# A change to a kernel

A Trainium2 kernel in Tile for eight cores. Each change is traced through the code before it is run; then its result is given, and at the end why.

## The inputs

From the reference program:

~~~python
D_MODEL = 1024
BATCH = 1
SEQ = 1024
DEPTH = 1
GRID_W = 64
CTX_LEN = 256
D_MIX = D_MODEL
D_CONV = D_MIX // 2
CONV_HEADS = 8
CONV_HEAD_DIM = D_CONV // CONV_HEADS
D_CONV_H = (CONV_HEADS // 2) * CONV_HEAD_DIM
D_SSM = D_MIX - D_CONV
SSM_GROUP = 16
SSM_GROUPS = D_SSM // SSM_GROUP
SSM_STATE = 64
D_IN = 3 * D_CONV + D_SSM
D_FF = 2816
N_MOD = 9
EPS = 1e-6
DT_MIN = 1e-3
DT_MAX = 1e-1
kernel_name = "hymba_style_conv_s5_macaron_dit_block"
_drawn_inputs = setup_float32
def setup_float32(seed: int = 0) -> dict:
    key = jax.random.key(0)
    ks = iter(jax.random.split(key, 40))
    f32 = jnp.float32
    def nrm(shape, scale):
        return scale * jax.random.normal(next(ks), shape, f32)
    def gain(shape):
        return 1.0 + nrm(shape, 0.05)
    L = DEPTH
    G, P, H = SSM_GROUPS, SSM_STATE, SSM_GROUP
    return {
        'x': nrm((BATCH, SEQ, D_MODEL), 1.0),
        'c': nrm((BATCH, D_MODEL), 1.0),
        'ctx': nrm((BATCH, CTX_LEN, D_MODEL), 1.0),
        'c_ctx': nrm((D_MODEL,), 1.0),
        'w_ada': nrm((L, D_MODEL, N_MOD * D_MODEL), 0.5 * D_MODEL ** -0.5),
        'b_ada': nrm((L, N_MOD * D_MODEL), 0.02),
        'ffn1_g_pre': gain((L, D_MODEL)),
        'ffn1_g_post': gain((L, D_MODEL)),
        'ffn1_w_gu': nrm((L, D_MODEL, 2 * D_FF), D_MODEL ** -0.5),
        'ffn1_w_down': nrm((L, D_FF, D_MODEL), D_FF ** -0.5),
        'mix_g_pre': gain((L, D_MODEL)),
        'mix_g_post': gain((L, D_MODEL)),
        'w_in': nrm((L, D_MODEL, D_IN), D_MODEL ** -0.5),
        'conv_w': nrm((L, 3, D_CONV), 3 ** -0.5),
        'ssm_lam_re': -0.5 + nrm((L, 2, G, P), 0.01),
        'ssm_lam_im': math.pi * jnp.arange(P, dtype=f32) + nrm((L, 2, G, P), 0.01),
        'ssm_log_dt': jax.random.uniform(next(ks), (L, 2, G), f32, math.log(DT_MIN), math.log(DT_MAX)),
        'ssm_b_re': nrm((L, 2, G, P, H), H ** -0.5),
        'ssm_b_im': nrm((L, 2, G, P, H), H ** -0.5),
        'ssm_c_re': nrm((L, 2, G, H, P), 0.5),
        'ssm_c_im': nrm((L, 2, G, H, P), 0.5),
        'ssm_d': nrm((L, D_SSM), 0.5),
        'w_glu': nrm((L, D_SSM, D_SSM), D_SSM ** -0.5),
        'b_glu': nrm((L, D_SSM), 0.02),
        'w_out': nrm((L, D_MIX, D_MODEL), D_MIX ** -0.5),
        'ffn2_g_pre': gain((L, D_MODEL)),
        'ffn2_g_post': gain((L, D_MODEL)),
        'ffn2_w_gu': nrm((L, D_MODEL, 2 * D_FF), D_MODEL ** -0.5),
        'ffn2_w_down': nrm((L, D_FF, D_MODEL), D_FF ** -0.5),
    }
def setup_float32(seed=0):
    import zlib
    import numpy as np
    out = dict(_drawn_inputs(seed))
    spreads = {}
    factors = {'ctx': 173.64,
     'c_ctx': 41.032,
     'ffn1_g_pre': 4.784,
     'ffn1_g_post': 6.721,
     'mix_g_post': 3.53,
     'ssm_lam_re': 200.0,
     'b_glu': 55.137,
     'ffn2_g_pre': 5.712,
     'ffn2_g_post': 7.574,
     'w_glu': 2.683,
     'ssm_lam_im': 3.648,
     'ssm_log_dt': 4.189,
     'ssm_b_re': 4.015,
     'ssm_b_im': 3.853,
     'ssm_c_re': 4.018,
     'ssm_c_im': 4.025}
    for name, (base, spread) in spreads.items():
        noise = np.random.default_rng([zlib.crc32(name.encode()), seed]).standard_normal(out[name].shape)
        drawn = base * np.exp(spread * noise) if base else spread * noise
        out[name] = jnp.asarray(drawn.astype(out[name].dtype))
    for name, factor in factors.items():
        out[name] = (out[name] * factor).astype(out[name].dtype)
    return out
def setup_inputs():
    return {k: jnp.asarray(v).astype(jnp.bfloat16) for k, v in setup_float32(0).items()}
~~~

## The kernel

This version passes the check below. Parts that the changes do not touch are left out, as marked.

~~~python
import math
import concourse.bass as bass
from concourse import mybir
from concourse.libnrt import CoreAddress, get_dma_mask_from_physical, logical_to_physical_core_id
from concourse.replica_groups import get_hbm_peer
BF = mybir.dt.bfloat16
F32 = mybir.dt.float32
I32 = mybir.dt.int32
AF = mybir.ActivationFunctionType
ALU = mybir.AluOpType
POOL = mybir.EngineType.Pool
P = 128
GROUPS = [list(range(8))]
EPS = 1e-6
MAGIC = 12582912.0
TWO_PI = 2.0 * math.pi
SIN_SCALE = TWO_PI * (1.0 - 3e-7)
NX, NC = 128, 32
NT = NX + NC
FG = [(0, 2), (2, 5), (5, 8), (8, 11)]
def input_shard_spec():
    c8 = ("core_a", "core_b", "hbm")
# ... lines 23 to 37 left out
class Kernel:
    def __init__(self, tc, ins, outs, pool, psum):
        self.tc, self.nc, self.ins, self.out = tc, tc.nc, ins, outs[0]
        self.pool, self.psum = pool, psum
        self.flip = 0
    def sb(self, shape, dtype, name, tag=None, bufs=1):
        if tag is None:
            return self.pool.tile(shape, dtype, name=name)
        return self.pool.tile(shape, dtype, name=name, tag=tag, bufs=bufs)
    def ps(self, shape, dtype, tag):
        return self.psum.tile(shape, dtype, name="ps_" + tag, tag=tag)
    def exchange(self, out, src, kind, pattern):
        with self.tc.collective(replica_groups=GROUPS, shared_outs=[out], sems=1) as cc:
            inc = cc.remote_dma_broadcast_einops(out, src, remote_sem=cc.sems[0], **{kind: pattern})
            cc.wait_inc(cc.sems[0], inc, acquire=[out])
    def to_peer(self, pairs, stream):
        tc = self.tc
        with tc.collective(replica_groups=GROUPS, shared_outs=[o for o, _ in pairs], sems=len(pairs), stream=stream) as cc:
            for arm in tc.SwitchCoreId([POOL], n=128):
                peer = get_hbm_peer(arm.pa)
                for (o, src), sem in zip(pairs, cc.sems):
                    cc.remote_dma(o, src, remote_sem=sem, pid=peer.peer_pid, routing_id=peer.peer_routing_id, dma_engine_mask=peer.peer_dma_mask)
            for (o, _), sem in zip(pairs, cc.sems):
                cc.wait_inc(sem, 16, acquire=[o])
    def rsqrt(self, v, shape, name, out=None):
        nc = self.nc
        y = self.sb(shape, F32, name + "_y")[:]
        t = self.sb(shape, F32, name + "_t")[:]
        nc.vector.tensor_scalar(out=y.bitcast(I32), in0=v.bitcast(I32), scalar1=1, scalar2=None, op0=ALU.arith_shift_right)
        nc.vector.tensor_scalar(out=y.bitcast(I32), in0=y.bitcast(I32), scalar1=-1.0, scalar2=float(0x5F3759DF), op0=ALU.mult, op1=ALU.add)
        for _ in range(2):
            nc.vector.scalar_tensor_tensor(out=t, in0=y, scalar=-0.5, in1=y, op0=ALU.mult, op1=ALU.mult)
            nc.vector.tensor_tensor(out=t, in0=t, in1=v, op=ALU.mult)
            nc.vector.scalar_tensor_tensor(out=y, in0=t, scalar=1.5, in1=y, op0=ALU.add, op1=ALU.mult)
        return y
    def evac(self, out, in_):
        self.flip ^= 1
        if self.flip:
            self.nc.scalar.copy(out=out, in_=in_)
        else:
            self.nc.vector.tensor_copy(out=out, in_=in_)
    def rms_scale(self, out, sums):
        t = self.sb(list(out.shape), F32, "rms", "rms", 2)[:]
        self.nc.scalar.activation(out=t, in_=sums, func=AF.Sqrt, scale=1.0 / 1024.0, bias=self.eps[:])
        with self.nc.allow_low_precision(reason="the scale multiplies bf16 activations"):
            self.nc.vector.reciprocal(out=out, in_=t)
    def preload(self, func, after):
        t = self.sb([1, 1], F32, "preload", "preload", 2)
        self.nc.scalar.activation(out=t[:], in_=after, func=func, scale=0.0, bias=self.eps[0:1, :])
    def hold(self, tile_elem, after, engine=None):
        if after is not None:
            (engine or self.nc.gpsimd).tensor_copy(out=tile_elem, in_=after)
    def load_gu(self, name, h, i, after=None, engine=None):
        src = self.ins[name][0].rearrange("(k p) c -> p k c", p=P)
        a, b = FG[i]
        w = self.sb([P, 8, 2, 128 * (b - a)], BF, name + str(i), "gu%d" % i)
        self.hold(w[0:1, 0, 0, 0:1], after, engine)
        for j in range(2):
            self.nc.sync.dma_start(out=w[:, :, j, :], in_=src[:, :, bass.ds(h * 1408 + (j * 2816 + a * 128), 128 * (b - a))])
        return w
    def load_down(self, name):
        return [self.load_down_part(name, i) for i in range(2)]
    def load_down_part(self, name, i, after=None):
        src = self.ins[name][0].rearrange("(f p) c -> p f c", p=P)
        a, b = ((0, 6), (6, 11))[i]
        w = self.sb([P, b - a, 1024], BF, name + str(i), "wd%d" % i)
        self.hold(w[0:1, 0, 0:1], after)
        self.nc.sync.dma_start(out=w[:], in_=src[:, a:b, :])
        return w
# ... lines 107 to 109 left out
        def mm(p, i, f, gu, k, j):
            cs = slice((f - FG[i][0]) * 128, (f - FG[i][0]) * 128 + 128)
            nc.tensor.matmul(p[:], lhsT=wgu[i][:, k, gu, cs], rhs=rhs(k, j), start=k == 0, stop=k == 7)
        def finish(pg, pu, f, cols):
            m = cols.stop - cols.start
            sg = self.sb([P, 2 * NT], BF, "ffn_sg", "ffn_sg", 2)
            nc.scalar.activation(out=sg[:, 0:m], in_=pg[:], func=AF.Silu)
            nc.vector.tensor_tensor(out=act[:, f, cols], in0=sg[:, 0:m], in1=pu[:], op=ALU.mult)
        work = [(0, None, 0)] + [(0, f, 1) for f in range(*FG[0])] + [(i, f, None) for i in (1, 2, 3) for f in range(*FG[i])]
        for step, (i, f, j) in enumerate(work):
# ... lines 120 to 139 left out
    def down_t(self, act, cols, wd, j, tag="y"):
        py = self.ps([P, 2, cols.stop - cols.start], F32, tag)
        for i in range(2):
            d = 2 * j + i
            for f in range(11):
                w = wd[0][:, f] if f < 6 else wd[1][:, f - 6]
                self.nc.tensor.matmul(py[:, i, :], lhsT=w[:, d * 128 : (d + 1) * 128], rhs=act[:, f, cols], start=f == 0, stop=f == 10)
        return py
    def down(self, act, cols, wd, half, plus=None):
        py = self.ps([P, 512], F32, "y")
        for f in range(11):
            w = wd[0][:, f] if f < 6 else wd[1][:, f - 6]
            self.nc.tensor.matmul(py[:], lhsT=act[:, f, cols], rhs=w[:, half * 512 : half * 512 + 512], start=f == 0, stop=f == 10 and not plus)
        if plus:
            self.nc.tensor.matmul(py[:], lhsT=plus[0][:], rhs=plus[1], start=False, stop=True)
        return py
    def spread(self, col, name, tag):
        bc = self.sb([P, 8, P], BF, name, tag)
        self.nc.gpsimd.tensor_copy(out=bc[:], in_=col.unsqueeze(2).to_broadcast([P, 8, P]))
        return bc
    def row_sums(self, bc, ident, tag):
        halves = []
        for half in range(2):
            ps = self.ps([P, 4, P], F32, tag)
            for k in range(4):
                self.nc.tensor.matmul(ps[:, k, :], lhsT=bc[:, 4 * half + k, :], rhs=ident, start=True, stop=True)
            halves.append(ps)
        return halves
    def row_of(self, halves, name):
        o = self.sb([P, 1024], BF, name)
        for half, ps in enumerate(halves):
            self.nc.scalar.copy(out=o[:, 512 * half : 512 * half + 512], in_=ps[:].rearrange("p k d -> p (k d)"))
        return o
    def keep_warm(self, rhs, n):
        p = self.ps([P, rhs.shape[-1]], F32, "g")
        for i in range(n):
            self.nc.tensor.matmul(p[:], lhsT=self.ones[:], rhs=rhs, start=True, stop=True)
    def build(self):
        tc, nc, ins, sb = self.tc, self.nc, self.ins, self.sb
        V = nc.vector
# ... lines 180 to 182 left out
        ident = sb([P, P], BF, "ident")
        nc.gpsimd.memset(ident[:], 0.0)
        nc.gpsimd.affine_select(out=ident[:], in_=ident[:], pattern=[[-1, P]], base=0, channel_multiplier=1, compare_op=ALU.not_equal, fill=1.0)
        self.ident = ident[:]
# ... lines 187 to 190 left out
        self.eps = sb([P, 1], F32, "eps")
# ... lines 192 to 227 left out
        def load_rest():
            wgu1.extend(self.load_gu("ffn1_w_gu", hf, i) for i in (2, 3))
            for i, r in enumerate(("re", "im")):
                for d in range(2):
                    nc.sync.dma_start(out=braw[i][64 * d : 64 * d + 64, :, :], in_=ins["ssm_b_" + r][0, d].rearrange("g p h -> p g h"))
                nc.sync.dma_start(out=craw[i][:], in_=ins["ssm_c_" + r][0].rearrange("d g h p -> (g h) d p"))
            for g in (1, 2):
                nc.sync.dma_start(out=wada[:, g], in_=wa[:, :, bass.ds(pid * 384 + g * 3072, 384)])
            return self.load_down("ffn1_w_down")
        def ada_matmuls(g):
            pa = self.ps([P, 3, 2], F32, "m")
            for i in range(3):
                for k in range(8):
                    nc.tensor.matmul(pa[:, i, :], lhsT=wada[:, g, k, i * 128 : (i + 1) * 128], rhs=cs[:, k, :], start=k == 0, stop=k == 7)
            return pa
        def ada_send(pas):
            n = 6 * len(pas)
            ma = sb([P, n], F32, "ma%d" % n)
            for i, pa in enumerate(pas):
                V.tensor_copy(out=ma[:, 6 * i : 6 * i + 6], in_=pa[:].rearrange("p i w -> p (i w)"))
            mr = sb([P, 8, n], F32, "mr%d" % n)
            self.exchange(mr[:], ma[:], "repeat", "R p f -> S p R f")
            return mr
        def finish_ada(g, mr, i=0):
            md[g] = sb([P, 24, 2], F32, "md%d" % g)
            V.tensor_tensor(out=md[g][:].rearrange("p (r i) w -> p r i w", i=3), in0=mr[:, :, 6 * i : 6 * i + 6].rearrange("p r (i w) -> p r i w", w=2), in1=vT[:, g * 24 : g * 24 + 24].rearrange("p (r i) -> p r i", i=3).unsqueeze(3).to_broadcast([P, 8, 3, 2]), op=ALU.add)
        def pre_mods(g, w):
            gs = sb([P, 8], F32, "gs%d%d" % (g, w))
            V.scalar_tensor_tensor(out=gs[:], in0=md[g][:, 8:16, w], scalar=1.0, in1=gcols[2 * g], op0=ALU.add, op1=ALU.mult)
            sh = sb([P, 8], F32, "sh%d%d" % (g, w))
            V.tensor_copy(out=sh[:], in_=md[g][:, 0:8, w])
            return gs, sh
        def post_mods(g, w, scale):
            gp = sb([P, 8], F32, "gp%d%d" % (g, w))
            V.scalar_tensor_tensor(out=gp[:], in0=md[g][:, 16:24, w], scalar=scale, in1=gcols[2 * g + 1], op0=ALU.mult, op1=ALU.mult)
            return gp
        with tc.manual_schedule(engines={mybir.EngineType.PE, mybir.EngineType.DVE, mybir.EngineType.Activation, POOL}):
# ... lines 265 to 296 left out
            XT = sb([P, 8, 2, NT], BF, "XT", "XT")
            def transpose8(src, n, sink, tags="mm", warm=0):
                for half in range(2):
                    pt = self.ps([P, 4, P], BF, tags[half])
                    for k in range(4):
                        kk = half * 4 + k
                        nc.tensor.transpose(pt[:, k, 0:n], src[0:n, kk * 128 : (kk + 1) * 128], ident[0:n, 0:n])
                    if warm:
                        self.keep_warm(self.ones[:], warm)
                    sink(slice(half * 4, half * 4 + 4), pt)
# ... lines 307 to 315 left out
                def sink(k, p):
                    copy = nc.scalar.copy if eng[k.start // 4] == "a" else V.tensor_copy
                    if i < 2:
                        copy(out=XT[:, k, i, NC:NT], in_=p[:])
                    else:
                        copy(out=XT[:, k, :, 0:NC], in_=p[:, :, 0:64].rearrange("p k (j t) -> p k j t", j=2))
# ... lines 322 to 335 left out
            def load_win(sec, slot, after=None):
                w = sb([P, 6144 if slot else 4096], BF, "win%d" % sec, "gu%d" % slot)
                self.hold(w[0:1, 0:1], after)
                win[sec] = w[:, 0:4096].rearrange("p (k c) -> p k c", k=8)
                nc.sync.dma_start(out=win[sec], in_=wi[:, :, sec * 512 : sec * 512 + 512])
                return w
            xT = sb([P, 8, NT], BF, "xT")
            gp0, late = [], []
            def small_vectors():
                pt = self.ps([P, 60], BF, "m")
                nc.tensor.transpose(pt[:], st2[0:60, :], ident[0:60, 0:60])
                V.tensor_copy(out=s2T[:], in_=pt[:])
# ... lines 348 to 352 left out
            GP = sb([P, 8, NT], BF, "GP")
# ... lines 354 to 370 left out
            def load_wins():
                load_win(3, 0)
                for sec in (1, 2):
                    load_win(sec, sec, late[0][0:1, 0, 0:1])
            then[7].append(load_wins)
            then[10].insert(0, modulations)
            act = self.gate_up(lambda k, j: XT[:, k].rearrange("p j t -> p (j t)") if j is None else XT[:, k, j], NT, wgu1, then)
            (GS, SH), shs, (gs2x, sh2x) = mv["t"], mv["shs"], mv["2"]
            selB, selT = self.selB, self.selT
            snd1 = sb([P, 8, NT], BF, "snd1", "own")
            for j in range(4):
                py = self.down_t(act, slice(NT, 2 * NT), wd1, j)
                nc.scalar.copy(out=snd1[:, 2 * j : 2 * j + 2, :], in_=py[:])
                if j == 0:
                    transpose8(xo, 128, lambda k, p: self.evac(xT[:, k, NC:NT], p[:]))
                elif j == 1:
                    transpose8(cc, 32, lambda k, p: self.evac(xT[:, k, 0:NC], p[:, :, 0:32]))
                    bcs = [self.spread(g[:], n, t) for g, n, t in zip(mv["gp"], ("gp1bc", "gp2bc"), ("row_bc", "xo"))]
                part()
            for _ in params:
                pass
            rc1 = sb([P, 8, NT], BF, "rc1", "rc")
            xg = sb([P, 8, NT], BF, "xg", "y")
            nc.gpsimd.tensor_tensor(out=xg[:], in0=xT[:], in1=GS[:], op=ALU.mult)
            self.to_peer([(rc1[:], snd1[:])], "f1")
            sqx = sb([P, 8, NT], BF, "sqx", "h")
            nc.scalar.activation(out=sqx[:], in_=xT[:], func=AF.Square)
            w = load_win(0, 3, rc1[0:1, 0, 0:1])
            wglu = w[:, 4096:6144].rearrange("p (k c) -> p k c", k=4)
            nc.sync.dma_start(out=wglu, in_=ins["w_glu"][0].rearrange("(k p) c -> p k c", p=P))
            y1, sqy, sqz, xz = (sb([P, 8, NT], BF, n, "A", 4) for n in ("y1", "sqy", "sqz", "xz"))
            z = sb([P, 8, NT], BF, "z", "r_z")
            zg = sb([P, 8, NT], BF, "zg", "n_pr")
            R = sb([P, 2, 2, 80], BF, "R")
            dg = sb([80, 2, 80], BF, "dgr", "dgr", 2)
            sm = sb([80, 2, 8], F32, "sm")
            TH = (slice(0, 80), slice(80, 160))
            stp = [self.ps([P, 4], F32, "m") for _ in TH]
            bcp = [None, None]
            twos = sb([P, 1], BF, "twos")
            V.memset(twos[:], 2.0)
            def sums(t, col, src, ks):
                for k in ks:
                    nc.tensor.matmul(stp[t][0:80, col : col + 1], lhsT=src[:, k, TH[t]], rhs=twos[:] if col == 1 else self.ones[:, 0:1], start=k == 0, stop=k == 7)
            def all_sums(t):
                for col, src in enumerate((sqy, xz, sqz)):
                    sums(t, col, src, range(8))
            def finish_y(t, j, py):
                k, c = slice(2 * j, 2 * j + 2), TH[t]
                E = V if t and j == 3 else nc.gpsimd
                V.tensor_tensor(out=y1[:, k, c], in0=rc1[:, k, c], in1=py[:], op=ALU.add)
                nc.scalar.activation(out=sqy[:, k, c], in_=y1[:, k, c], func=AF.Square)
                V.tensor_tensor(out=z[:, k, c], in0=y1[:, k, c], in1=GP[:, k, c], op=ALU.mult)
                nc.scalar.activation(out=sqz[:, k, c], in_=z[:, k, c], func=AF.Square)
                V.tensor_tensor(out=xz[:, k, c], in0=z[:, k, c], in1=xT[:, k, c], op=ALU.mult)
                E.tensor_tensor(out=zg[:, k, c], in0=z[:, k, c], in1=GS[:, k, c], op=ALU.mult)
            def inv_sqrt(t, i, src):
                q = sm[:, t, 2 + i : 3 + i]
                if i == 0:
                    V.tensor_copy(out=sm[:, t, 4:7], in_=stp[t][0:80, 1:4])
                nc.scalar.activation(out=q, in_=src, func=AF.Sqrt, scale=1.0 / 1024.0, bias=self.eps[0:80])
                V.reciprocal(out=sm[:, t, i : i + 1], in_=q)
                d = sb([80, 80], BF, "dgr", "dgr", 2)
                V.tensor_scalar(out=d[:], in0=ident[0:80, 0:80], scalar1=sm[:, t, i : i + 1], scalar2=None, op0=ALU.mult)
                return d
            def spread_scale(t, i, d):
                if i == 0:
                    bcp[t] = self.ps([P, 2, 80], F32, "g")
                nc.tensor.matmul(bcp[t][:, i, :], lhsT=self.ones[0:80, :], rhs=d[:], start=True, stop=True)
                nc.scalar.copy(out=R[:, t, i, :], in_=bcp[t][:, i, :])
            def second_sum(t):
                V.tensor_scalar(out=sm[:, t, 7:8], in0=sm[:, t, 5:6], scalar1=sm[:, t, 0:1], scalar2=sm[:, t, 4:5], op0=ALU.mult, op1=ALU.add)
                V.tensor_scalar(out=sm[:, t, 7:8], in0=sm[:, t, 7:8], scalar1=sm[:, t, 0:1], scalar2=sm[:, t, 6:7], op0=ALU.mult, op1=ALU.add)
                return sm[:, t, 7:8]
            def bc(t, i, n):
                return R[:, t, i].unsqueeze(1).to_broadcast([P, n, 80])
            def scaled_residual(t, j):
                k, c = slice(4 * j, 4 * j + 4), TH[t]
                V.tensor_tensor(out=zg[:, k, c], in0=zg[:, k, c], in1=bc(t, 0, 4), op=ALU.mult)
                V.tensor_tensor(out=zg[:, k, c], in0=zg[:, k, c], in1=xg[:, k, c], op=ALU.add)
            def down_own(t, j):
                return self.down_t(act, TH[t], wd1, j, "yu"[j % 2])
            def project_u(pu, t, js):
                for i in js:
                    for k in range(8):
                        nc.tensor.matmul(pu[:, i, :], lhsT=win[3][:, k, 128 * i : 128 * i + 128], rhs=zg[:, k, TH[t]], start=k == 0, stop=k == 7)
            sndu = sb([P, 8, NT // 2], BF, "sndu", "snd", 2)
            def split_u(t, pu):
                tmp = sb([P, 4, 80], BF, "utmp", "rot", 8)
                V.tensor_tensor(out=tmp[:], in0=pu[:], in1=bc(t, 1, 4), op=ALU.mult)
                for b in range(2):
                    for q in range(2):
                        (nc.gpsimd if b and q else V).tensor_tensor(out=sndu[64 * q : 64 * q + 64, b::2, 40 * t : 40 * t + 40], in0=tmp[64 * b : 64 * b + 64, :, q::2], in1=ush[64 * b : 64 * b + 64, :, 40 * t : 40 * t + 40], op=ALU.add)
            py = [down_own(0, j) for j in range(3)]
            pu3 = self.ps([P, 4, 2], F32, "g")
            for i in range(4):
                for k in range(8):
                    nc.tensor.matmul(pu3[:, i, :], lhsT=win[3][:, k, 128 * i : 128 * i + 128], rhs=shs[:, k, :], start=k == 0, stop=k == 7)
            ushc = sb([P, 4, 2], BF, "ushc")
            nc.scalar.copy(out=ushc[:], in_=pu3[:])
            for t in range(2):
                sums(t, 3, sqx, range(8))
            finish_y(0, 0, py[0])
            py.append(down_own(0, 3))
            for j in range(1, 4):
                finish_y(0, j, py[j])
            ush = sb([P, 4, 80], BF, "ush")
            nc.gpsimd.tensor_copy(out=ush[:, :, 0:16], in_=ushc[:, :, 0:1].to_broadcast([P, 4, 16]))
            nc.gpsimd.tensor_copy(out=ush[:, :, 16:80], in_=ushc[:, :, 1:2].to_broadcast([P, 4, 64]))
            p1 = down_own(1, 0)
            all_sums(0)
            d = inv_sqrt(0, 0, stp[0][0:80, 0:1])
            finish_y(1, 0, p1)
            p1 = down_own(1, 1)
            spread_scale(0, 0, d)
            total = second_sum(0)
            finish_y(1, 1, p1)
            d = inv_sqrt(0, 1, total)
            p1 = down_own(1, 2)
            spread_scale(0, 1, d)
            scaled_residual(0, 0)
            finish_y(1, 2, p1)
            p1 = down_own(1, 3)
            scaled_residual(0, 1)
            finish_y(1, 3, p1)
            x1 = xT
            def residual(t, c):
                nc.gpsimd.tensor_tensor(out=z[:, :, c], in0=z[:, :, c], in1=R[:, t, 0, c.start - 80 * t :].unsqueeze(1).to_broadcast([P, 8, c.stop - c.start]), op=ALU.mult)
                nc.gpsimd.tensor_tensor(out=x1[:, :, c], in0=x1[:, :, c], in1=z[:, :, c], op=ALU.add)
            pu = [self.ps([P, 4, 80], F32, "y") for _ in TH]
            all_sums(1)
            project_u(pu[0], 0, (0, 1))
            d = inv_sqrt(1, 0, stp[1][0:80, 0:1])
            spread_scale(1, 0, d)
            project_u(pu[0], 0, (2, 3))
            total = second_sum(1)
            scaled_residual(1, 0)
            d = inv_sqrt(1, 1, total)
            scaled_residual(1, 1)
            pm = self.within_chunk(0)
            spread_scale(1, 1, d)
            residual(0, slice(NC, 80))
            split_u(0, pu[0])
            project_u(pu[1], 1, range(4))
            split_u(1, pu[1])
            self.chunk_matrix(pm, 0)
            wd2 = [self.load_down_part("ffn2_w_down", 0)]
            rcvu = sb([P, 8, NT // 2], BF, "rcvu", "rcv", 1)
            self.exchange(rcvu[:], sndu[:], "rearrange", "R p S f -> S p R f")
            residual(1, slice(80, NT))
            pm = self.within_chunk(1)
            self.chunk_matrix(pm, 1)
            gp1row = self.row_of(self.row_sums(bcs[0], ident[:], "u"), "gp1row")
            h = sb([P, 8, NT], BF, "h")
            for t, c in ((0, slice(NC, 80)), (1, slice(80, NT))):
                V.tensor_tensor(out=h[:, :, c], in0=zg[:, :, c], in1=R[:, t, 1, c.start - 80 * t :].unsqueeze(1).to_broadcast([P, 8, c.stop - c.start]), op=ALU.mult)
                V.tensor_tensor(out=h[:, :, c], in0=h[:, :, c], in1=SH[:, :, c], op=ALU.add)
            def w_in_conv(sec, name, tag="y"):
                pc = self.ps([P, 4, NX], F32, tag)
                for a in range(4):
                    for k in range(8):
                        c0 = a * 128
                        nc.tensor.matmul(pc[:, a, :], lhsT=win[sec][:, k, c0 : c0 + 128], rhs=h[:, k, NC:NT], start=k == 0, stop=k == 7)
                o = sb([P, 4, NX], BF, name, "rc" if name == "vv" else name, 1)
                nc.scalar.copy(out=o[:], in_=pc[:])
                return o
            wout = sb([P, 8, 1024], BF, "wout", "wada")
# ... lines 538 to 542 left out
            for j in range(2):
# ... lines 544 to 547 left out
                pr = pu[:].rearrange("p i (r c) -> p i r c", c=20)
                g = slice(2 * j, 2 * j + 2)
                nc.scalar.copy(out=Uf[:, g, 0:32].rearrange("p i (r c) -> p i r c", c=4), in_=pr[:, :, :, 0:4])
                V.tensor_copy(out=Uf[:, g, 32:160].rearrange("p i (r c) -> p i r c", c=16), in_=pr[:, :, :, 4:20])
            vs = [self.state_inputs(Uf, j) for j in range(2)]
# ... lines 553 to 559 left out
            gs1 = [self.scan(t01, 1, 0), self.scan(t11, 1, 1)]
            st1 = self.unrotate(gs1, 1, V)
            sndc = sb([64, 8, NX], BF, "sndc", "snd", 2)
            for b in range(2):
                sl = slice(64 * b, 64 * b + 64)
                V.tensor_tensor(out=sndc[:, b::2, :], in0=cg[sl], in1=vv[sl], op=ALU.mult)
            rcvc = sb([64, 18, 64], BF, "rcvc")
            nc.gpsimd.memset(rcvc[:, 0:18:17], 0.0)
            self.exchange(rcvc[:, 1:17].rearrange("p (r a) t -> p r (a t)", r=8), sndc[:], "rearrange", "R p S f -> S p R f")
            x1t = sb([P, 1024], BF, "x1t", "own")
            for half in range(2):
                pt = self.ps([P, 4, P], BF, "m")
                for k in range(4):
                    nc.tensor.transpose(pt[:, k, :], x1[:, 4 * half + k, NC:NT], ident[:])
                nc.scalar.copy(out=x1t[:, 512 * half : 512 * half + 512], in_=pt[:].rearrange("p k d -> p (k d)"))
            bg = w_in_conv(0, "bg", "m")
            yg = sb([P, 4, 128], BF, "ge_y")
            self.readout(Uf, st0, yg, 0)
            self.readout(Uf, st1, yg, 1)
            sndy = sb([P, 8, NX // 2], BF, "sndy", "snd", 2)
            sy = sndy[:].rearrange("p s (c t) -> p t (s c)", t=4)
            for th in range(2):
                pt = self.ps([P, 2, 128], F32, "u")
                for t in range(2):
                    for g in range(4):
                        nc.tensor.matmul(pt[:, t, :], lhsT=selT[:, 2 * th + t, g].rearrange("p q c -> p (q c)"), rhs=yg[:, g, :], start=g == 0, stop=g == 3)
                (V.tensor_copy if th else nc.scalar.copy)(out=sy[:, 2 * th : 2 * th + 2, :], in_=pt[:])
            rcvy = sb([P, 8, NX // 2], BF, "rcvy", "rcv", 1)
            self.exchange(rcvy[:], sndy[:], "rearrange", "R p S f -> S p R f")
            mixr = sb([P, 8, NX], BF, "mixr", "mix", 2)
            mixv = sb([P, 8, NX], BF, "mixv", "mix", 2)
            bgl = sb([P, 4], F32, "bgl")
            V.tensor_scalar(out=bgl[:], in0=s2T[:, 16:20], scalar1=0.5, scalar2=None, op0=ALU.mult)
            sndv = sb([64, 8, NX], BF, "sndv", "snd", 2)
            dg = self.dg
            for half in range(2):
                pc = self.ps([64, 8, 64], F32, "g")
                r0 = 1 + 8 * half
                nc.tensor.matmul(pc[:], lhsT=dg[:, 0, :], rhs=rcvc[:, r0 : r0 + 8, :], start=True, stop=False)
                nc.tensor.matmul(pc[:, :, 1:64], lhsT=dg[:, 1, :], rhs=rcvc[:, r0 : r0 + 8, 0:63], start=False, stop=False)
                nc.tensor.matmul(pc[:, :, 0:63], lhsT=dg[:, 2, :], rhs=rcvc[:, r0 : r0 + 8, 1:64], start=False, stop=False)
                nc.tensor.matmul(pc[:], lhsT=dg[:, 3, :], rhs=rcvc[:, r0 - 1 : r0 + 7, :], start=False, stop=False)
                nc.tensor.matmul(pc[:], lhsT=dg[:, 4, :], rhs=rcvc[:, r0 + 1 : r0 + 9, :], start=False, stop=True)
                if half == 1:
                    for q in range(2):
                        for b in range(2):
                            (nc.scalar.copy if b else V.tensor_copy)(out=mixr[64 * b : 64 * b + 64, 4:8, 64 * q : 64 * q + 64], in_=rcvy[64 * q : 64 * q + 64, b::2])
                (V.tensor_copy if half else nc.scalar.copy)(out=sndv[:, 4 * half : 4 * half + 4, :], in_=pc[:].rearrange("p (s a) t -> p s (a t)", a=2))
            rcvv = sb([64, 8, NX], BF, "rcvv")
            self.exchange(rcvv[:], sndv[:], "rearrange", "R p S f -> S p R f")
            wgu2.append(self.load_gu("ffn2_w_gu", hf, 1, rcvv[0:1, 0, 0:1]))
            wd2.append(self.load_down_part("ffn2_w_down", 1, rcvv[0:1, 0, 0:1]))
            po = [self.ps([P, 256], F32, t) for t in "yymm"]
            sg = sb([P, 4, P], BF, "sig", "A", 4)
            for m in range(4):
                pz = self.ps([P, P], F32, ("g", "u")[m % 2])
                for k in range(4):
                    nc.tensor.matmul(pz[:], lhsT=wglu[:, k, m * 128 : (m + 1) * 128], rhs=mixr[:, 4 + k, :], start=k == 0, stop=k == 3)
                nc.scalar.activation(out=sg[:, m, :], in_=pz[:], func=AF.Tanh, bias=bgl[:, m : m + 1])
                V.scalar_tensor_tensor(out=mixv[:, 4 + m].rearrange("p (t q) -> p q t", q=2), in0=sg[:, m].rearrange("p (q t) -> p q t", q=2), scalar=1.0, in1=mixr[:, 4 + m].rearrange("p (q t) -> p q t", q=2), op0=ALU.add, op1=ALU.mult)
            for b in range(2):
                V.tensor_copy(out=mixr[64 * b : 64 * b + 64, 0:4], in_=rcvv[:, b::2])
            V.tensor_tensor(out=mixv[:, 0:4, :], in0=mixr[:, 0:4, :], in1=bg[:], op=ALU.mult)
            self.preload(AF.Sqrt, sg[0:1, 3, 0:1])
            tiny = [sb([P, 1], F32, "m2_t%d" % i)[:] for i in range(8)]
            x1sq = sb([P, 1024], BF, "x1sq", "A", 4)
# ... lines 626 to 637 left out
            def x1z(a, b):
                c = slice(256 * a, 256 * b)
                V.scalar_tensor_tensor(out=junk()[:, 0 : 256 * (b - a)], in0=z[:, c], scalar=2.0, in1=x1t[:, c], op0=ALU.mult, op1=ALU.mult, accum_out=st[:, 1, a : a + 1])
            def zz(a, b):
                nc.scalar.activation(out=junk()[:, 0 : 256 * (b - a)], in_=z[:, 256 * a : 256 * b], func=AF.Square, accum_out=st[:, 2, a : a + 1])
            def yy(i):
                nc.scalar.activation(out=junk()[:, 0:256], in_=po[i][:], func=AF.Square, accum_out=st[:, 0, i : i + 1])
            def scaled(i):
                V.tensor_tensor(out=z[:, qs[i]], in0=po[i][:], in1=gp1row[:, qs[i]], op=ALU.mult)
# ... lines 647 to 694 left out
        for half in range(2):
# ... lines 696 to 735 left out
    def ssm_decay(self, vT, pdt):
        nc, sb = self.nc, self.sb
        G = nc.gpsimd
# ... lines 739 to 751 left out
    def ssm_params(self, ident, vT, s2T, braw, craw):
        nc, sb = self.nc, self.sb
        V = nc.vector
        def tt(o, a, b, op):
            V.tensor_tensor(out=o, in0=a, in1=b, op=op)
        def ts(o, a, s1, s2, o0, o1):
            V.tensor_scalar(out=o, in0=a, scalar1=s1, scalar2=s2, op0=o0, op1=o1) if s2 is not None else V.tensor_scalar(out=o, in0=a, scalar1=s1, scalar2=None, op0=o0)
# ... lines 759 to 767 left out
        self.skip = sb([P, 4, P], BF, "skip")
        for g in range(4):
            nc.gpsimd.tensor_scalar(out=self.skip[:, g, :], in0=ident[:], scalar1=s2T[:, 24 + g : 25 + g], scalar2=None, op0=ALU.mult)
        dg = self.dg = sb([64, 5, 64], BF, "dg")
        cw = sb([64, 5], F32, "cw")
        mh = s2T[0:64, 23:24]
        V.tensor_copy(out=cw[:, 0:1], in_=s2T[0:64, 21:22])
        V.tensor_scalar(out=cw[:, 1:3], in0=s2T[0:64, 20:23:2], scalar1=mh, scalar2=None, op0=ALU.mult)
        V.tensor_tensor(out=cw[:, 3:5], in0=s2T[0:64, 20:23:2], in1=cw[:, 1:3], op=ALU.subtract)
# ... lines 777 to 781 left out
        a, b, mag = self.a, self.b, self.mag
        def frac(dst, src, add, scratch=None):
            t = scratch if scratch is not None else sb(list(dst.shape), F32, "fr%d" % self.nfr, "fr%d" % dst.shape[-1], 1)
            self.nfr += 1
            if add:
                ts(dst, src, add, None, ALU.add, None)
            elif dst is not src:
                V.tensor_copy(out=dst, in_=src)
            ts(t[:], dst, MAGIC, None, ALU.add, None)
            ts(t[:], t[:], MAGIC, None, ALU.subtract, None)
            tt(dst, dst, t[:], ALU.subtract)
# ... lines 793 to 817 left out
        self.Z = sb([P, 4, 240], BF, "Zr"), sb([P, 4, 240], BF, "Zi")
        W = self.W = [sb([P, 4, 17, 16], BF, "W%d" % i) for i in range(2)]
# ... lines 820 to 822 left out
        V.tensor_copy(out=p8[:], in_=fs[:, :, 10])
# ... lines 824 to 838 left out
        V.scalar_tensor_tensor(out=t0[:], in0=mag[:, :, 9], scalar=1.0, in1=tanh_a[:], op0=ALU.add, op1=ALU.mult)
        tt(t0[:], t0[:], cs[:, :, 9], ALU.mult)
        V.scalar_tensor_tensor(out=t1[:], in0=sh2[:], scalar=-2.0, in1=sh2[:], op0=ALU.mult, op1=ALU.mult)
        tt(re1[:], t0[:], t1[:], ALU.add)
        V.tensor_copy(out=im1[:], in_=Li[:, :, 9])
# ... lines 844 to 847 left out
        V.reciprocal(out=den[:], in_=den[:])
# ... lines 849 to 867 left out
        C = []
# ... lines 869 to 874 left out
        def products(lre, lim, x, y, nm):
            bl = lambda t: t.unsqueeze(3).to_broadcast([P, 4, 9, 16])
            bx = lambda t: t[:].unsqueeze(2).to_broadcast([P, 4, 9, 16])
            q = [sb([P, 4, 9, 16], F32, "cm_%s%d" % (nm, i), "A", 4) for i in range(4)]
            for i, (l, v) in enumerate(((lre, x), (lim, y), (lim, x), (lre, y))):
                if i == 2 and nm == "c":
                    yield
                V.tensor_tensor(out=q[i][:], in0=bl(l), in1=bx(v), op=ALU.mult)
            return q
        yield
        F, B = slice(0, 64), slice(64, 128)
# ... lines 886 to 888 left out
        for i in range(2):
            bl = sb([P, 4, 9, 16], BF, "BQ%d" % i, ("rcv", "cg")[i])
            V.tensor_tensor(out=bl[:], in0=q[2 * i][:], in1=q[2 * i + 1][:], op=ALU.add if i else ALU.subtract)
            bls.append(bl)
        for z, src in zip(self.Z, (Br, Bi)):
            nc.gpsimd.tensor_copy(out=z[:, :, 112:128], in_=src[:])
        yield
        yield
        self.BL = []
        for i, bl in enumerate(bls):
            pt = self.ps([P, 2, 4, P], BF, "m")
            o = sb([P, 4, P], BF, "BLT%d" % i)
            for d in range(2):
                for g in range(4):
                    nc.tensor.transpose(pt[:, d, g, :], bl[:, g, 1 - d : 9 - d].rearrange("p s h -> p (s h)"), ident[:])
            for d in range(2):
                nc.scalar.copy(out=o[:, :, 64 * d : 64 * d + 64], in_=pt[:, d, :, 64 * d : 64 * d + 64])
            self.BL.append(o)
            yield
        q = yield from products(Lr[:, :, 0:9], Li[:, :, 0:9], C[0], C[1], "c")
        yield
        fl = lambda t: t.rearrange("p g n h -> p g (n h)")
        for r, o in ((F, 8), (B, 0)):
            V.tensor_tensor(out=W[0][r, :, o : o + 9], in0=q[0][r], in1=q[1][r], op=ALU.subtract)
            V.scalar_tensor_tensor(out=fl(W[1][r, :, o : o + 9]), in0=fl(q[2][r]), scalar=-1.0, in1=fl(q[3][r]), op0=ALU.mult, op1=ALU.subtract)
        self.W = W
        yield
    def within_chunk(self, half):
        Zr, Zi = self.Z
        pm = self.ps([P, 2, P], F32, "g")
        for gg in range(2):
            g = 2 * half + gg
            for s in range(8):
                for i, (z, w) in enumerate(((Zr, self.W[0]), (Zi, self.W[1]))):
                    self.nc.tensor.matmul(pm[:, gg, :], lhsT=z[:, g, 112 - 16 * s : 240 - 16 * s], rhs=w[:, g, 8 - s : 16 - s, :].rearrange("p t h -> p (t h)"), start=s == 0 and i == 0, stop=False)
            self.nc.tensor.matmul(pm[:, gg, :], lhsT=self.ident, rhs=self.skip[:, g, :], start=False, stop=True)
        return pm
    def chunk_matrix(self, pm, half):
        if half == 0:
            self.M = self.sb([P, 4, P], BF, "Mx")
        self.nc.scalar.copy(out=self.M[:, 2 * half : 2 * half + 2, :], in_=pm[:])
    def state_inputs(self, Uf, j):
        nc, sb = self.nc, self.sb
        v = []
        for i, tag in enumerate(("g", "u")):
            p = self.ps([P, 2, 160], F32, tag)
            for gg in range(2):
                g = 2 * j + gg
                nc.tensor.matmul(p[0:64, gg, :], lhsT=self.BL[i][:, g, 0:64], rhs=Uf[:, g, :], start=True, stop=True)
                for c in (slice(0, 32), slice(32, 160)):
                    nc.tensor.matmul(p[64:128, gg, c], lhsT=self.BL[i][:, g, 64:128], rhs=Uf[:, g, c][:, ::-1], start=True, stop=True)
            o = sb([P, 2, 160], BF, "v%d%d" % (i, j))
            nc.scalar.copy(out=o[:], in_=p[:])
            v.append(o)
        return v
    def rotate(self, v, j, i, E):
        gs = slice(2 * j, 2 * j + 2)
        ta, tb = (self.sb([P, 2, 160], BF, "rot%d%d%s" % (i, j, n), "rot", 8) for n in "ab")
        E.tensor_tensor(out=ta[:], in0=v[i][:], in1=self.cosT[:, gs], op=ALU.mult)
        E.tensor_tensor(out=tb[:], in0=v[1 - i][:], in1=(self.nsinT if i else self.sinT)[:, gs], op=ALU.mult)
        E.tensor_tensor(out=ta[:], in0=ta[:], in1=tb[:], op=ALU.add)
        return ta
    def scan(self, t, j, i):
        g = self.sb([P, 2, 160], BF, "gs%d%d" % (i, j))
        fl = lambda x: x.rearrange("p g n -> p (g n)")
        self.nc.vector.tensor_tensor_scan(out=fl(g[:]), data0=fl(self.rho[:, 2 * j : 2 * j + 2]), data1=fl(t[:]), initial=0.0, op0=ALU.mult, op1=ALU.add)
        return g
    def unrotate(self, gs, j, E):
        p = self.sb([P, 4, 2, 128], BF, "prd%d" % j, ("n_pr", "r_z")[j])
        gr, gi = (g[:, :, 31:159] for g in gs)
        co, si, ns = (t[:, 2 * j : 2 * j + 2, 31:159] for t in (self.cosT, self.sinT, self.nsinT))
        for i, (a, b) in enumerate(((gr, co), (gi, ns), (gr, si), (gi, co))):
            E.tensor_tensor(out=p[:, i], in0=a, in1=b, op=ALU.mult)
        return p
    def readout(self, Uf, st, yg, j):
        nc = self.nc
        py = self.ps([P, 2, 128], F32, "y")
        for gg in range(2):
            g = 2 * j + gg
            nc.tensor.matmul(py[:, gg, :], lhsT=self.M[:, g, :], rhs=Uf[:, g, 32:160], start=True, stop=False)
            for i in range(4):
                w = self.W[i // 2]
                nc.tensor.matmul(py[:, gg, :], lhsT=w[:, g, 9:17].rearrange("p t h -> p (t h)"), rhs=st[:, i, gg, :], start=False, stop=False)
                nc.tensor.matmul(py[:, gg, :], lhsT=w[:, g, 0:8].rearrange("p t h -> p (t h)"), rhs=st[:, i, gg, ::-1], start=False, stop=i == 3)
        nc.scalar.activation(out=yg[:, 2 * j : 2 * j + 2, :], in_=py[:], func=AF.Gelu_apprx_tanh)
def kernel(tc, ins, outs):
    with tc.tile_pool(name="sb", bufs=1) as pool, tc.tile_pool(name="ps", bufs=2, space=bass.MemoryType.PSUM) as psum:
        with tc.manual_schedule(engines={mybir.EngineType.SP}):
            Kernel(tc, ins, outs, pool, psum).build()
~~~

## The check

Each version is built for the chip and then run in the instruction-level simulator with its race detector on. The run must end, and the outputs must be finite and agree with the reference within bounds. A version can fail by a data race, a semaphore race, a deadlock, NaN or inf, wrong values, a read of memory that it has not written, or a refusal by the build. The simulator fills memory that was never written with NaN and refuses most reads of bytes that still belong to an earlier tile. Tile gives a tile its slot at its first write; tiles of one tag take their slots in the order in which the code first writes them, while other ready work may be reordered; a deadlock over slots is found when the kernel is built.

## Change 1, to the kernel above

~~~diff
--- before.py
+++ after.py
@@ -402,7 +402,6 @@
             z = sb([P, 8, NT], BF, "z", "r_z")
             zg = sb([P, 8, NT], BF, "zg", "n_pr")
             R = sb([P, 2, 2, 80], BF, "R")
-            dg = sb([80, 2, 80], BF, "dgr", "dgr", 2)
             sm = sb([80, 2, 8], F32, "sm")
             TH = (slice(0, 80), slice(80, 160))
             stp = [self.ps([P, 4], F32, "m") for _ in TH]
@@ -424,12 +423,14 @@
                 nc.scalar.activation(out=sqz[:, k, c], in_=z[:, k, c], func=AF.Square)
                 V.tensor_tensor(out=xz[:, k, c], in0=z[:, k, c], in1=xT[:, k, c], op=ALU.mult)
                 E.tensor_tensor(out=zg[:, k, c], in0=z[:, k, c], in1=GS[:, k, c], op=ALU.mult)
-            def inv_sqrt(t, i, src):
-                q = sm[:, t, 2 + i : 3 + i]
-                if i == 0:
-                    V.tensor_copy(out=sm[:, t, 4:7], in_=stp[t][0:80, 1:4])
-                nc.scalar.activation(out=q, in_=src, func=AF.Sqrt, scale=1.0 / 1024.0, bias=self.eps[0:80])
-                V.reciprocal(out=sm[:, t, i : i + 1], in_=q)
+            def inv_sqrt(t, i, src, step):
+                if step == 0:
+                    q = sm[:, t, 2 + i : 3 + i]
+                    nc.scalar.activation(out=q, in_=src, func=AF.Sqrt, scale=1.0 / 1024.0, bias=self.eps[0:80])
+                    if i == 0:
+                        V.tensor_copy(out=sm[:, t, 4:7], in_=stp[t][0:80, 1:4])
+                    return q
+                V.reciprocal(out=sm[:, t, i : i + 1], in_=src)
                 d = sb([80, 80], BF, "dgr", "dgr", 2)
                 V.tensor_scalar(out=d[:], in0=ident[0:80, 0:80], scalar1=sm[:, t, i : i + 1], scalar2=None, op0=ALU.mult)
                 return d
@@ -461,55 +462,60 @@
                 for b in range(2):
                     for q in range(2):
                         (nc.gpsimd if b and q else V).tensor_tensor(out=sndu[64 * q : 64 * q + 64, b::2, 40 * t : 40 * t + 40], in0=tmp[64 * b : 64 * b + 64, :, q::2], in1=ush[64 * b : 64 * b + 64, :, 40 * t : 40 * t + 40], op=ALU.add)
-            py = [down_own(0, j) for j in range(3)]
+            py = [down_own(0, j) for j in range(4)]
+            for j in range(4):
+                finish_y(0, j, py[j])
+            p1 = down_own(1, 0)
             pu3 = self.ps([P, 4, 2], F32, "g")
             for i in range(4):
                 for k in range(8):
                     nc.tensor.matmul(pu3[:, i, :], lhsT=win[3][:, k, 128 * i : 128 * i + 128], rhs=shs[:, k, :], start=k == 0, stop=k == 7)
             ushc = sb([P, 4, 2], BF, "ushc")
             nc.scalar.copy(out=ushc[:], in_=pu3[:])
-            for t in range(2):
-                sums(t, 3, sqx, range(8))
-            finish_y(0, 0, py[0])
-            py.append(down_own(0, 3))
-            for j in range(1, 4):
-                finish_y(0, j, py[j])
             ush = sb([P, 4, 80], BF, "ush")
             nc.gpsimd.tensor_copy(out=ush[:, :, 0:16], in_=ushc[:, :, 0:1].to_broadcast([P, 4, 16]))
             nc.gpsimd.tensor_copy(out=ush[:, :, 16:80], in_=ushc[:, :, 1:2].to_broadcast([P, 4, 64]))
-            p1 = down_own(1, 0)
-            all_sums(0)
-            d = inv_sqrt(0, 0, stp[0][0:80, 0:1])
+            sums(0, 3, sqx, range(8))
             finish_y(1, 0, p1)
             p1 = down_own(1, 1)
+            all_sums(0)
+            d = inv_sqrt(0, 0, stp[0][0:80, 0:1], 0)
+            finish_y(1, 1, p1)
+            p1 = down_own(1, 2)
+            sums(1, 3, sqx, range(8))
+            d = inv_sqrt(0, 0, d, 1)
+            finish_y(1, 2, p1)
+            p1 = down_own(1, 3)
             spread_scale(0, 0, d)
             total = second_sum(0)
-            finish_y(1, 1, p1)
-            d = inv_sqrt(0, 1, total)
-            p1 = down_own(1, 2)
-            spread_scale(0, 1, d)
-            scaled_residual(0, 0)
-            finish_y(1, 2, p1)
-            p1 = down_own(1, 3)
-            scaled_residual(0, 1)
             finish_y(1, 3, p1)
             x1 = xT
             def residual(t, c):
                 nc.gpsimd.tensor_tensor(out=z[:, :, c], in0=z[:, :, c], in1=R[:, t, 0, c.start - 80 * t :].unsqueeze(1).to_broadcast([P, 8, c.stop - c.start]), op=ALU.mult)
                 nc.gpsimd.tensor_tensor(out=x1[:, :, c], in0=x1[:, :, c], in1=z[:, :, c], op=ALU.add)
             pu = [self.ps([P, 4, 80], F32, "y") for _ in TH]
+            pm = self.ps([P, 2, P], F32, "g")
+            self.within_chunk(pm, 0)
+            d0 = inv_sqrt(0, 1, total, 0)
             all_sums(1)
+            scaled_residual(0, 0)
+            d1 = inv_sqrt(1, 0, stp[1][0:80, 0:1], 0)
+            scaled_residual(0, 1)
+            d1 = inv_sqrt(1, 0, d1, 1)
+            total = second_sum(1)
+            d0 = inv_sqrt(0, 1, d0, 1)
+            residual(0, slice(NC, 80))
             project_u(pu[0], 0, (0, 1))
-            d = inv_sqrt(1, 0, stp[1][0:80, 0:1])
-            spread_scale(1, 0, d)
+            spread_scale(1, 0, d1)
+            spread_scale(0, 1, d0)
             project_u(pu[0], 0, (2, 3))
-            total = second_sum(1)
+            self.within_chunk(pm, 1)
+            d1 = inv_sqrt(1, 1, total, 0)
             scaled_residual(1, 0)
-            d = inv_sqrt(1, 1, total)
+            d1 = inv_sqrt(1, 1, d1, 1)
             scaled_residual(1, 1)
-            pm = self.within_chunk(0)
-            spread_scale(1, 1, d)
-            residual(0, slice(NC, 80))
+            spread_scale(1, 1, d1)
+            residual(1, slice(80, NT))
             split_u(0, pu[0])
             project_u(pu[1], 1, range(4))
             split_u(1, pu[1])
@@ -517,8 +523,9 @@
             wd2 = [self.load_down_part("ffn2_w_down", 0)]
             rcvu = sb([P, 8, NT // 2], BF, "rcvu", "rcv", 1)
             self.exchange(rcvu[:], sndu[:], "rearrange", "R p S f -> S p R f")
-            residual(1, slice(80, NT))
-            pm = self.within_chunk(1)
+            pm = self.ps([P, 2, P], F32, "g")
+            for g in (2, 3):
+                self.within_chunk(pm, g)
             self.chunk_matrix(pm, 1)
             gp1row = self.row_of(self.row_sums(bcs[0], ident[:], "u"), "gp1row")
             h = sb([P, 8, NT], BF, "h")
@@ -566,12 +573,6 @@
             rcvc = sb([64, 18, 64], BF, "rcvc")
             nc.gpsimd.memset(rcvc[:, 0:18:17], 0.0)
             self.exchange(rcvc[:, 1:17].rearrange("p (r a) t -> p r (a t)", r=8), sndc[:], "rearrange", "R p S f -> S p R f")
-            x1t = sb([P, 1024], BF, "x1t", "own")
-            for half in range(2):
-                pt = self.ps([P, 4, P], BF, "m")
-                for k in range(4):
-                    nc.tensor.transpose(pt[:, k, :], x1[:, 4 * half + k, NC:NT], ident[:])
-                nc.scalar.copy(out=x1t[:, 512 * half : 512 * half + 512], in_=pt[:].rearrange("p k d -> p (k d)"))
             bg = w_in_conv(0, "bg", "m")
             yg = sb([P, 4, 128], BF, "ge_y")
             self.readout(Uf, st0, yg, 0)
@@ -586,6 +587,12 @@
                 (V.tensor_copy if th else nc.scalar.copy)(out=sy[:, 2 * th : 2 * th + 2, :], in_=pt[:])
             rcvy = sb([P, 8, NX // 2], BF, "rcvy", "rcv", 1)
             self.exchange(rcvy[:], sndy[:], "rearrange", "R p S f -> S p R f")
+            x1t = sb([P, 1024], BF, "x1t", "own")
+            for half in range(2):
+                pt = self.ps([P, 4, P], BF, "m")
+                for k in range(4):
+                    nc.tensor.transpose(pt[:, k, :], x1[:, 4 * half + k, NC:NT], ident[:])
+                nc.scalar.copy(out=x1t[:, 512 * half : 512 * half + 512], in_=pt[:].rearrange("p k d -> p (k d)"))
             mixr = sb([P, 8, NX], BF, "mixr", "mix", 2)
             mixv = sb([P, 8, NX], BF, "mixv", "mix", 2)
             bgl = sb([P, 4], F32, "bgl")
@@ -913,16 +920,12 @@
             V.scalar_tensor_tensor(out=fl(W[1][r, :, o : o + 9]), in0=fl(q[2][r]), scalar=-1.0, in1=fl(q[3][r]), op0=ALU.mult, op1=ALU.subtract)
         self.W = W
         yield
-    def within_chunk(self, half):
-        Zr, Zi = self.Z
-        pm = self.ps([P, 2, P], F32, "g")
-        for gg in range(2):
-            g = 2 * half + gg
-            for s in range(8):
-                for i, (z, w) in enumerate(((Zr, self.W[0]), (Zi, self.W[1]))):
-                    self.nc.tensor.matmul(pm[:, gg, :], lhsT=z[:, g, 112 - 16 * s : 240 - 16 * s], rhs=w[:, g, 8 - s : 16 - s, :].rearrange("p t h -> p (t h)"), start=s == 0 and i == 0, stop=False)
-            self.nc.tensor.matmul(pm[:, gg, :], lhsT=self.ident, rhs=self.skip[:, g, :], start=False, stop=True)
-        return pm
+    def within_chunk(self, pm, g):
+        o = pm[:, g % 2, :]
+        for s in range(8):
+            for z, w in zip(self.Z, self.W):
+                self.nc.tensor.matmul(o, lhsT=z[:, g, 112 - 16 * s : 240 - 16 * s], rhs=w[:, g, 8 - s : 16 - s, :].rearrange("p t h -> p (t h)"), start=s == 0 and w is self.W[0], stop=False)
+        self.nc.tensor.matmul(o, lhsT=self.ident, rhs=self.skip[:, g, :], start=False, stop=True)
     def chunk_matrix(self, pm, half):
         if half == 0:
             self.M = self.sb([P, 4, P], BF, "Mx")
~~~

### Trace

1. Hunks, in order.
 - The tile `dg` of tag "dgr" is dropped. The `d` tiles inside `inv_sqrt` still use that tag.
 - `inv_sqrt` gets a `step`. Step 0 does the Sqrt (and the copy of `sm` columns 4:7) and returns `q`. Step 1 does the reciprocal and builds `d`.
 - The main sequence is reordered. Four `down_own(0, j)` come first, `pu3` moves behind `p1`, and `sums(0, 3)` and `sums(1, 3)` separate. `pm` is now allocated by the caller and filled in pieces, the two halves' `inv_sqrt` and `spread_scale` interleave, and the residuals move. Tags touched: PSUM "y", "u", "g", "m"; SBUF "dgr".
 - The second `pm` (g = 2, 3) is filled after the exchange of `rcvu`.
 - The `x1t` transposes (PSUM "m") move behind the exchange of `rcvy`.
 - `within_chunk(pm, g)` now does one g into `pm[:, g % 2, :]`.

2. Removed `dg`: does anything use it? The local name is next set by `dg = self.dg`, before the convolution reads it. The removed tile was never written in the printed lines, so no data goes with it. The tag's largest tile becomes [80, 80].

3. `inv_sqrt` values. For i = 0, `q = sm[:, t, 2:3]` is written by ScalarE from `stp[t]` column 0. VectorE copies columns 1:4 to `sm` 4:7, and step 1 reads `src`, which is that `q`. At the step-1 calls, `d = inv_sqrt(0, 0, d, 1)`, `d1 = inv_sqrt(1, 0, d1, 1)`, `d0 = inv_sqrt(0, 1, d0, 1)` and `d1 = inv_sqrt(1, 1, d1, 1)` each pass the matching step-0 result. `total` for t = 0 is consumed by `d0 = inv_sqrt(0, 1, total, 0)` before `total = second_sum(1)` rebinds it. `second_sum(t)` reads `sm` 0, 4, 5 and 6, which were written by then for both t. Names and bytes are in order.

4. Accumulation bits in `stp`. Column 3 of `stp[0]` is a finished group (k = 0..7) before `all_sums(0)` opens columns 0, 1 and 2 one at a time. `start` clears bits over the bank and quadrants, but leaves data, as the Trainium skill's PSUM page says. No group is open when another starts. `stp[1]` behaves the same. The two "m" slots hold `stp[0]` and `stp[1]`, and no other "m" tile is first written before their last reads.

5. PSUM slots in general. The pool is `bufs=2`, and `ps` passes no other count. Printed tags are m, y, g and u, so 4 × 2 = 8 banks are all taken and each tag has exactly two slots.

6. Tags "y" and "u". The order on "y" is py[0], py[2], p1 of (1,0), p1 of (1,2), pu[0], pu[1]. The third needs py[0] released, and its reader in `finish_y(0, 0, py[0])` depends only on matmuls already issued. The fourth needs py[2], read by `finish_y(0, 2)`. pu[0] needs (1,0) and pu[1] needs (1,2), both read before. On "u" the order is py[1], py[3], (1,1), (1,3), with earlier readers likewise. No cycle here.

7. Tag "g". First writes in code order, after the `gate_up` tiles:
 - `pu3`, whose last access is `nc.scalar.copy(out=ushc[:], in_=pu3[:])`, issued soon after.
 - `bcp[0]`, by `spread_scale(0, 0, d)`.
 - `pm`, by `self.within_chunk(pm, 0)`.
 - `bcp[1]`, by `spread_scale(1, 0, d1)`.
 - then the second `pm`.
 With two slots, `pu3` in A and `bcp[0]` in B, `pm` can take A after `pu3`'s copy. So at `spread_scale(1, 0, d1)` the slots hold `bcp[0]` and `pm`.

8. Question: is one of these two released before `bcp[1]` is first written? `spread_scale` allocates only under `if i == 0: bcp[t] = self.ps([P, 2, 80], F32, "g")`, so for i = 1 it writes `bcp[t][:, 1, :]` of the existing tile. The new lines read:
 `project_u(pu[0], 0, (0, 1))`
 `spread_scale(1, 0, d1)`
 `spread_scale(0, 1, d0)`
 `project_u(pu[0], 0, (2, 3))`
 `self.within_chunk(pm, 1)`
 The last accesses of `bcp[0]` are the matmul and ScalarE copy of `spread_scale(0, 1, d0)`, after the first write of `bcp[1]`. The last accesses of `pm` are `within_chunk(pm, 1)` on TensorE and `self.chunk_matrix(pm, 0)` on ScalarE, later still. Neither slot is free.

9. Question: could the scheduler put `spread_scale(0, 1, d0)` first? The block is under `with tc.manual_schedule(engines={mybir.EngineType.PE, mybir.EngineType.DVE, mybir.EngineType.Activation, POOL})`, which fixes PE and Activation to code order. The matmul into `bcp[1][:, 0, :]` stands ahead of the matmul into `bcp[0][:, 1, :]` on PE. The first waits for the slot of `bcp[0]` (or `pm`), whose release depends on all its accessors, the second matmul included. The second waits behind the first. That is a cycle with no data value in it.

10. Check against the old order. There, `spread_scale(0, 0)` and `spread_scale(0, 1)` both came before `spread_scale(1, 0)`, so `bcp[0]` was finished. `pm` was first written after `bcp[1]`, so at most `bcp[1]` and `pm` lived together. The new order makes three "g" tiles live at once: `bcp[0]`, `pm`, `bcp[1]`.

11. Remaining places.
 - "dgr" order: (0,0), (1,0), (0,1), (1,1) in two slots. The third needs (0,0), read by `spread_scale(0, 0, d)` earlier on PE. The fourth needs (1,0), read by `spread_scale(1, 0, d1)`, which is the blocked matmul. So "dgr" adds no cycle of its own.
 - `residual(0, ...)` reads `R[:, 0, 0]`, written by `spread_scale(0, 0, d)`, and overwrites z and xT, whose readers `finish_y`, `xg` and `sqx` come earlier. Tile orders those.
 - `within_chunk`: `w is self.W[0]` holds for the first of the zip, so `start` falls on the first of 16 products. g = 0 is closed by `stop=True` before g = 1 opens in the same bank.
 - The later `x1t` reads x1 after both residuals and comes before its readers.

12. Weighing. One certain fault was found: three live tiles on the two "g" banks, with the release of `bcp[0]` behind the write that needs it on an in-order PE. It does not depend on timing, and slot deadlocks are found when the kernel is built, ahead of any run. The unseen lines can add "g" tiles but no slots. The forecast is a deadlock at `spread_scale(1, 0, d1)`.

Verdict before the run: it deadlocks (chance of passing: 3 in 100).

### Result

The version deadlocked.

~~~text
concourse.bass_interp.DeadlockException: Deadlock detected!
Tile ps_g_1665 (needed by I-1666, InstMatmult from kernel.py::440) is waiting for a slot of tag 'g' of pool 'ps' (bufs=2); all of that tag's slots are held by ps_g_1577, ps_g_1590.
If the tiles on a line above must be live at the same time, raise bufs= for their tag or give some of them another tag.
Core 0, ins I-1667, InstTensorCopy from kernel.py::441 deadlocked waiting for instruction I-1666, InstMatmult from kernel.py::440 to complete in instruction I-1667
Core 0, ins I-1668, InstMatmult from kernel.py::440 deadlocked waiting for instruction I-1666, InstMatmult from kernel.py::440 to start in instruction I-1668
Core 0, ins I-1669, InstTensorCopy from kernel.py::441 deadlocked waiting for instruction I-1668, InstMatmult from kernel.py::440 to complete in instruction I-1669
Core 0, ins I-1669, InstTensorCopy from kernel.py::441 deadlocked waiting for instruction I-1667, InstTensorCopy from kernel.py::441 to start in instruction I-1669
Core 0, ins I-1670, InstMatmult from kernel.py::457 deadlocked waiting for instruction I-1668, InstMatmult from kernel.py::440 to start in instruction I-1670
Core 0, ins I-1671, InstMatmult from kernel.py::457 deadlocked waiting for instruction I-1670, InstMatmult from kernel.py::457 to start in instruction I-1671
Core 0, ins I-1672, InstMatmult from kernel.py::457 deadlocked waiting for instruction I-1671, InstMatmult from kernel.py::457 to start in instruction I-1672
Core 0, ins I-1675, InstMatmult from kernel.py::457 deadlocked waiting for instruction I-1674, InstMatmult fro
~~~

## Trying a fix

Steps 8 and 9 found it. `ps_g_1665` is `bcp[1]`, needed by matmul I-1666 at line 440; `ps_g_1577` and `ps_g_1590` are `bcp[0]` and `pm`. I-1668 at line 440, the last matmul into `bcp[0]`, waits behind I-1666 on TensorE. The message is cut after I-1675.

~~~diff
--- before.py
+++ after.py
@@ -507,6 +507,6 @@
             residual(0, slice(NC, 80))
             project_u(pu[0], 0, (0, 1))
+            spread_scale(0, 1, d0)
             spread_scale(1, 0, d1)
-            spread_scale(0, 1, d0)
             project_u(pu[0], 0, (2, 3))
             self.within_chunk(pm, 1)
~~~

With `spread_scale(0, 1, d0)` first, the last matmul and copy of `bcp[0]` precede the first write of `bcp[1]`, so only two "g" tiles are live. `d0` depends on VectorE and ScalarE work issued earlier, and both "dgr" slots are released before the (1, 1) tile. No space is added. The remaining risk is a second fault hidden by the build stop, perhaps around the moved `x1t` or in left-out lines. Chance of passing: 88 in 100.

The patched version passed the check.

The run confirms that exchanging the two `spread_scale` calls lets the new schedule build and pass; the patched version was not run on a chip. The patch cures the fault for the check. Only the order of those two calls is given up: `bcp[1]` is now first written after `bcp[0]` is copied out. No other printed place shows the same slip.

## Why change 1 failed

The rule decides it: a first write that waits for a slot never gets one when every tile holding a slot of that tag has an access still to come that must follow the waiting write, by the fixed order of an engine or by a dependency. Here `bufs=2` gives two slots, and `manual_schedule` keeps the remaining TensorE accesses of `bcp[0]` and `pm` behind the first write of `bcp[1]`. Before the change, `spread_scale(0, 1, d)` preceded `spread_scale(1, 0, d)`, and `pm` was first written after both.

On a chip. The build stops while the instructions are being ordered, so no program exists and nothing reaches a chip.

The trace in hindsight. The forecast was right, and steps 7 to 9 decided it. One clause of step 6 is too narrow: the reader in `finish_y(0, 0, py[0])` does not depend only on matmuls, since it also reads `rc1`, which comes from the peer; the result does not turn on that. Step 11's "dgr" order (0,0), (1,0), (0,1), (1,1) holds, and it stays the same in the patched version, since only the two `spread_scale` calls are exchanged. The message bears out step 9: the scheduler did not swap the two matmuls. The `gate_up` tiles in step 7 rested on left-out lines, but the result does not turn on them. No second fault showed: the patched version keeps the new `inv_sqrt` and `residual` order and passed.

To carry over. When a reorder moves accesses to tiles that share a tag, list each tile's first write and last access in the new order and count how many are live against `bufs`. Where the count exceeds `bufs`, ask whether any holder's last access can run without the waiting write. Where the issue order is fixed by hand, a later access on the same engine cannot overtake that write.
